# A change to a kernel

A Trainium2 kernel in raw Bass. Each change is traced through the code before it is run; then its result is given, and at the end why.

## The inputs

From the reference program:

~~~python
D_MODEL = 1024
BATCH = 1
SEQ = 512
DEPTH = 1
DEC_BATCH = 1
DEC_SEQ = 64
PAST_LEN = 256
CHUNK = 64
D_MIX = D_MODEL
D_CONV = 3 * D_MIX // 8
CONV_WIDTH = 3
D_POOL = D_MIX // 4
POOL_WINDOWS = (2, 4, 8, 16)
N_POOL_GROUPS = 4
POOL_GROUP = D_POOL // N_POOL_GROUPS
POOL_HIST = max(POOL_WINDOWS) - 1
D_SGU = D_MIX - D_CONV - D_POOL
SGU_HEADS = 4
SGU_HEAD_DIM = D_SGU // SGU_HEADS
SGU_LEN = 128
D_PROJ = 3 * D_CONV + D_POOL + 2 * D_SGU
SPLIT_POINTS = (D_CONV, 2 * D_CONV, 3 * D_CONV, 3 * D_CONV + D_POOL, 3 * D_CONV + D_POOL + D_SGU)
N_GROUPS = 4
EXPERTS_PER_GROUP = 8
N_EXPERTS = N_GROUPS * EXPERTS_PER_GROUP
TOP_K_FINE = 2
D_EXPERT = D_MODEL // 2
EPS = 1e-6
kernel_name = 'hybrid_conv_pool_sgu_hiermoe_stream_step'
_drawn_inputs = setup_inputs
def setup_inputs(seed: int = 0) -> dict:
    key = jax.random.key(seed)
    ks = jax.random.split(key, 24)
    f32 = jnp.float32
    nrm = lambda k, shape, s: (jax.random.normal(k, shape, f32) * s)
    return {
        'x_prompt': nrm(ks[0], (BATCH, SEQ, D_MODEL), 1.0),
        'x_sample': nrm(ks[1], (DEC_BATCH, DEC_SEQ, D_MODEL), 1.0),
        'state_conv': nrm(ks[2], (DEPTH, DEC_BATCH, CONV_WIDTH - 1, D_CONV), 1.0),
        'state_pool': nrm(ks[3], (DEPTH, DEC_BATCH, POOL_HIST, D_POOL), 1.0),
        'norm1_g': 1.0 + nrm(ks[4], (DEPTH, D_MODEL), 0.02),
        'w_in': nrm(ks[5], (DEPTH, D_MODEL, D_PROJ), D_MODEL ** -0.5),
        'conv_w': nrm(ks[6], (DEPTH, CONV_WIDTH, D_CONV), CONV_WIDTH ** -0.5),
        'pool_w': nrm(ks[7], (DEPTH, N_POOL_GROUPS, POOL_GROUP, POOL_GROUP), POOL_GROUP ** -0.5),
        'pool_scale': 1.0 + nrm(ks[8], (DEPTH, D_POOL), 0.02),
        'sgu_w': nrm(ks[9], (DEPTH, SGU_HEADS, SGU_LEN, SGU_LEN), SGU_LEN ** -0.5),
        'sgu_b': 1.0 + nrm(ks[10], (DEPTH, SGU_HEADS, SGU_LEN), 0.02),
        'w_out': nrm(ks[11], (DEPTH, D_MIX, D_MODEL), D_MIX ** -0.5),
        'norm2_g': 1.0 + nrm(ks[12], (DEPTH, D_MODEL), 0.02),
        'router_coarse_w': nrm(ks[13], (DEPTH, D_MODEL, N_GROUPS), D_MODEL ** -0.5),
        'router_coarse_b': nrm(ks[14], (DEPTH, N_GROUPS), 0.01),
        'router_fine_w': nrm(ks[15], (DEPTH, D_MODEL, N_EXPERTS), D_MODEL ** -0.5),
        'router_fine_b': nrm(ks[16], (DEPTH, N_EXPERTS), 0.01),
        'moe_w_gate': nrm(ks[17], (DEPTH, N_EXPERTS, D_MODEL, D_EXPERT), D_MODEL ** -0.5),
        'moe_w_up': nrm(ks[18], (DEPTH, N_EXPERTS, D_MODEL, D_EXPERT), D_MODEL ** -0.5),
        'moe_w_down': nrm(ks[19], (DEPTH, N_EXPERTS, D_EXPERT, D_MODEL), D_EXPERT ** -0.5),
        'final_norm_g': 1.0 + nrm(ks[20], (D_MODEL,), 0.02),
    }
def setup_inputs(seed=0):
    import zlib
    import numpy as np
    out = dict(_drawn_inputs(seed))
    spreads = {}
    factors = {'pool_scale': 15.471,
     'sgu_b': 11.641,
     'router_coarse_b': 11.887,
     'router_fine_b': 14.236,
     'final_norm_g': 25.744,
     'norm2_g': 5.523,
     'state_conv': 4.623}
    for name, (base, spread) in spreads.items():
        noise = np.random.default_rng([zlib.crc32(name.encode()), seed]).standard_normal(out[name].shape)
        drawn = base * np.exp(spread * noise) if base else spread * noise
        out[name] = __import__('jax').numpy.asarray(drawn.astype(out[name].dtype))
    for name, factor in factors.items():
        out[name] = (out[name] * factor).astype(out[name].dtype)
    return out
~~~

## The kernel

This version passes the check below. Parts that the changes do not touch are left out, as marked.

~~~python
import concourse.bass as bass
from concourse import mybir
from concourse.alu_op_type import AluOpType as ALU
F32 = mybir.dt.float32
BF16 = mybir.dt.bfloat16
F32R = mybir.dt.float32r
I32 = mybir.dt.int32
ACT = mybir.ActivationFunctionType
AX = mybir.AxisListType
P = 128
D = 1024
KD = D // P
# ... lines 13 to 23 left out
NG, EPG, NE = 4, 8, 32
# ... lines 25 to 40 left out
NSLOT = 3
# ... lines 42 to 79 left out
def build(nc, x_prompt, x_sample, state_conv, state_pool, norm1_g, w_in, conv_w, pool_w, pool_scale,
# ... lines 81 to 195 left out
    nblk = post("nblk", [P, 3, NE])
    t_o = post("t_o", [P, NOV, NE])
    at_k = post("at_k", [P, 5, NT * 2])
    t_k = post("t_k", [P, NT * 2, MAX_J])
    back = region(routing_at, where["zp"])
    y_hi = [back(f"y_hi{b}", [P, D // 2], F32R) for b in range(2)]
    y_lo = [back(f"y_lo{b}", [P, D // 2], F32R) for b in range(2)]
    home = [back(f"home{b}", [P, T], F32R) for b in range(2)]
    p1 = region(where["zp"], pool_end)
    cbuf = p1("cbuf", [P, 3, T])
    junk = nc.alloc_sbuf_tensor_at("junk", [P, D], F32, offset=where["win_a"])
    junk_last = nc.alloc_sbuf_tensor_at("junk_last", [P, D], F32, offset=where["mixT"])
    yconv = p1("yconv", [P, 3, YC])
    p2 = region(where["zp"], pool_end)
    hn2p = p2("hn2p", [P, 2, D])
    hn2T = [p2("hn2T_0", [P, KD, P]),
            nc.alloc_sbuf_tensor_at("hn2T_1", [P, KD, P], F32, offset=hn2T_at)]
    tri_b = p2("tri_b", [P, P], BF16)
    ones_b = p2("ones_b", [P, P], BF16)
    EARLY = 3
    RAW = 2
    t_g = p2("t_g", [P, NT, NG])
    Mb = p2("Mb", [P, NT + 1, NE], BF16)
    oh_g = p2("oh_g", [P, EARLY, NG])
    t_ge = p2("t_ge", [P, EARLY, NG, EPG])
    sel = p2("sel", [P, EARLY, EPG])
    t_e = p2("t_e", [P, EARLY, EPG])
    oh_k = p2("oh_k", [P, EARLY, 2, EPG])
    oh_both = p2("oh_both", [P, EARLY, EPG])
    p3 = region(where["zp"], pool_end)
    xg = p3("xg", [P, NSLOT, D // 2])
    onehot_s = p3("onehot_s", [P, NT * 2, 2, BLK], F32R)
    onehot_c = p3("onehot_c", [P, NT * 2, NOV])
    onehot_p = p3("onehot_p", [P, NT * 2, 3, NOV], F32R)
    third = region(where["onehot_s"], pool_end)
    y_hi.append(third("y_hi2", [P, D // 2], F32R))
    y_lo.append(third("y_lo2", [P, D // 2], F32R))
    home.append(third("home2", [P, T], F32R))
    xT_past = nc.alloc_sbuf_tensor_at("xT_past", [P, KD // 2, P], F32, offset=where["xg"])
    scaled_x = w1[SPARE][:, 0, 0:2, :].rearrange("p k f -> p (k f)")
    choices = memb[:].rearrange("p t k e -> p (t k) e")
    ps = nc.alloc_psum_tensor("ps", [P, 8, 512], F32)
    def con(name):
        a, b = CONSTS[name]
        return cst[:, a:b]
    ident = con("ident")
    sem = nc.alloc_semaphore
    consts_in, params_in, sguw_in, sgub_in = sem("consts_in"), sem("params_in"), sem("sguw_in"), sem("sgub_in")
    x_in = [sem(f"x_in{j}") for j in range(NT)]
    wi_in = {g: sem(f"wi_in_{g}") for g in "puchb"}
    wi_in_v = [sem(f"wi_in_v{i}") for i in range(4)]
    V_ROWS = [slice(i * KD // 4, (i + 1) * KD // 4) for i in range(4)]
    v_hi, v_lo, wi_hi_ready, wi_lo_ready = sem("v_hi"), sem("v_lo"), sem("wi_hi_ready"), sem("wi_lo_ready")
    hT_hi_ready, hT_lo_ready = sem("hT_hi_ready"), sem("hT_lo_ready")
    wo_hi_ready, wo_lo_ready, mix_hi_ready, mix_lo_ready = (sem("wo_hi_ready"), sem("wo_lo_ready"),
                                                            sem("mix_hi_ready"), sem("mix_lo_ready"))
    g1_in = sem("g1_in")
    poolw_in, router_in, wo_in, gf_in = (sem("poolw_in"), sem("router_in"),
                                                sem("wo_in"), sem("gf_in"))
    zeroed, tri_ready, rw_ready = sem("zeroed"), sem("tri_ready"), sem("rw_ready")
    g2p_in, pick_ready, picked, rows_taken = sem("g2p_in"), sem("pick_ready"), sem("picked"), sem("rows_taken")
    prm_ps, prm_ready, wm_ps, wm_ready = sem("prm_ps"), sem("prm_ready"), sem("wm_ps"), sem("wm_ready")
    hist_ready = sem("hist_ready")
    warm, std1, h_ready, hT_ps = sem("warm"), sem("std1"), sem("h_ready"), sem("hT_ps")
    v_ps, v_ready = sem("v_ps"), sem("v_ready")
    proj_ps, evac_act, evac_dve = sem("proj_ps"), sem("evac_act"), sem("evac_dve")
    sgu_ps, sgu_read, sgu_ready = sem("sgu_ps"), sem("sgu_read"), sem("sgu_ready")
    pooled_ready, pool_ps, pool_ready = sem("pooled_ready"), sem("pool_ps"), sem("pool_ready")
    st_ready, st_ps, st_rows, st_out = sem("st_ready"), sem("st_ps"), sem("st_rows"), sem("st_out")
    wo_ps, x2_ready, std2, hn2_ready = sem("wo_ps"), sem("x2_ready"), sem("std2"), sem("hn2_ready")
    hn2_out = [sem("hn2_out0"), sem("hn2_out1"), sem("hn2_out_last")]
    inv2 = sem("inv2")
    hn2T_ps, hn2T_ready, L_ps, L_ready = sem("hn2T_ps"), sem("hn2T_ready"), sem("L_ps"), sem("L_ready")
    gdiff_ready, gexp_ready, kdiff_ready, kexp_ready = (sem("gdiff_ready"), sem("gexp_ready"),
                                                        sem("kdiff_ready"), sem("kexp_ready"))
    memb_ready, pos_ps, onehot_ready, idx_ps, idx_ready, nov_ready = (
        sem("memb_ready"), sem("pos_ps"), sem("onehot_ready"), sem("idx_ps"), sem("idx_ready"),
        sem("nov_ready"))
    xg_zero, rows_in = sem("xg_zero"), sem("rows_in")
    w1_in = [[sem(f"w1_in{s}_{half}") for half in range(2)] for s in range(NSLOT)]
    wd_in = [sem(f"wd_in{s}") for s in range(NSLOT)]
    xg_in = [sem(f"xg_in{s}") for s in range(NSLOT)]
    w1_first, quarter_ps = sem("w1_first"), sem("quarter_ps")
    w1_last, wd_last, home_last = sem("w1_last"), sem("wd_last"), sem("home_last")
    w1_past, wd_past, xg_past = [sem(f"w1_past{half}") for half in range(2)], sem("wd_past"), sem("xg_past")
    idc_ready, idc_seen = sem("idc_ready"), sem("idc_seen")
    picks_ready, rows_ready, gates_ready, routed = (sem("picks_ready"), sem("rows_ready"), sem("gates_ready"),
                                                    sem("routed"))
    def block_sems(tag):
        return {name: sem(name + tag) for name in ("xT_ps", "xT_ready", "half_ps", "gu_ps", "silu_ready", "h_exp",
                                                   "hexT_ps", "hexT_ready", "dn_ps", "hi_ready", "lo_ready",
                                                   "home_ps", "added")}
    main, spill = block_sems(""), block_sems("_past")
    std3, rstd_ready, scaled, y_done = sem("std3"), sem("rstd_ready"), sem("scaled"), sem("y_done")
    out_ready = [sem(f"out_ready{j}") for j in range(NT)]
    dve_step, act_step = sem("dve_step"), sem("act_step")
    CHUNKS = [("p", 0), ("p", 1)] + [(g, q) for g in "uchb" for q in range(3)]
    NCH = len(CHUNKS)
    MIX_ORDER = (6, 7, 5, 3, 4, 0, 1, 2)
    WO_PIECES = ((1, 4, 6, 5), (1, 6, 8, 5), (0, 0, 2, 8), (0, 2, 4, 8), (0, 4, 6, 8), (0, 6, 8, 11), (1, 0, 2, 11),
                 (1, 2, 4, 11))
    WO_FIRST = 6
    nth = {ch: n for n, ch in enumerate(CHUNKS)}
    ON_ACT = "puc"
    WARM_START = (3, 1)
    def evacuated(eng, n):
        mine = CHUNKS[n][0] in ON_ACT
        count = sum((g in ON_ACT) == mine for g, _ in CHUNKS[:n + 1])
        eng.wait_ge(evac_act if mine else evac_dve, count)
    def pair(n):
        return 2 * (n % 2)
    halves = ((0, 0, HT), (1, HT, T))
    segs = ((0, 0, HT, 0, 0), (1, 0, SEQ - HT, HT, 0), (1, SEQ - HT, HT, SEQ, 1))
    def blocks_past(eng, before, body, after):
        eng.wait_ge(nov_ready, 1)
        count = eng.value_load(nov[0:1, 0:1], min_val=0, max_val=NOV)
        with eng.If(count > 0):
            before()
            with eng.Fori(0, count) as b:
                body(b)
            after(count)
    hn2_last = x_sb[P - DEC:P, NT - 1, :]
    LOGITS_BANK = (6, 7, 6, 3, 6)
    def rows_landed(n):
        return 16 * (n // NSLOT + (n % NSLOT > 0))
# ... lines 321 to 326 stand in the diff
    LAST_ORDER = (0, 1, 2, 3, 4)
    LAST_BANKS = (LOW, HIGH, (0, 1), (2, 3), LOW)
    def places_in_pair(p):
        return (LAST_ORDER, LAST_BANKS) if p == NPAIR - 1 else (ORDER, BANKS)
    SUMMED = 3
    def whole_row(j):
        a, b = LAST_BANKS[j]
        return ps[0:TOK[j], a:b + 1, :].rearrange("p b c -> p (b c)")
    def added_by(p, j):
        return p * NT + places_in_pair(p)[0].index(j) + 1
    with nc.Block() as block:
        @block.sync
        def _(sp):
            x_rows = [x_prompt[0, j * P:(j + 1) * P, :] for j in range(4)] + [x_sample[0]]
            wi_v = w_in[0].rearrange("(k p) n -> p k n", p=P)
            def load_wi_v(i):
                sp.dma_start(wi["v"][:, V_ROWS[i], :], wi_v[:, V_ROWS[i], COL_V:COL_V + D_SGU]).then_inc(wi_in_v[i], 16)
            def load_wi(g, a, n):
                sp.dma_start(wi[g][:], wi_v[:, :, a:a + n]).then_inc(wi_in[g], 16)
            def load_x(j):
                sp.dma_start(x_sb[0:TOK[j], j, :], x_rows[j]).then_inc(x_in[j], 16)
            load_x(0)
            sp.dma_start(gain[:], norm1_g[0:1, :].broadcast_to([P, D])).then_inc(g1_in, 16)
            sp.dma_start(cst[:], consts[:, 0:NKEPT]).then_inc(consts_in, 16)
            load_wi_v(0)
            load_wi_v(1)
            load_x(1)
            load_wi_v(2)
            load_wi_v(3)
            for j in range(2, NT):
                load_x(j)
            sp.dma_start(sguw[:], sgu_w[0].rearrange("h i j -> i h j")).then_inc(sguw_in, 16)
            sp.dma_start(prm[R_CW:R_PS, :], conv_w[0].rearrange("k (q p) -> (k q) p", p=P)).then_inc(params_in, 16)
            sp.dma_start(prm[R_PS:R_SC, :], pool_scale[0].rearrange("(q p) -> q p", p=P)).then_inc(params_in, 16)
            sp.dma_start(prm[R_SC:R_SP, :], state_conv[0, 0].rearrange("r (q p) -> (r q) p", p=P)).then_inc(params_in, 16)
            sp.dma_start(prm[R_SP:R_G2, :], state_pool[0, 0].rearrange("r (q p) -> (r q) p", p=P)).then_inc(params_in, 16)
            sp.dma_start(prm[R_G2:R_ALL, :], norm2_g[0].rearrange("(k p) -> k p", p=P)).then_inc(params_in, 16)
            load_wi("p", COL_P, D_POOL)
            load_wi("u", COL_U, D_SGU)
            for head in range(HEADS):
                for q in range(3):
                    a, b = max(head * HEAD_DIM, q * P), min((head + 1) * HEAD_DIM, (q + 1) * P)
                    if a < b:
                        sp.dma_start(bfull[a - q * P:b - q * P, q, :],
                                     sgu_b[0, head:head + 1, :].broadcast_to([b - a, P])).then_inc(sgub_in, 16)
            sp.wait_ge(zeroed, 2)
            for g in range(4):
                r, a = g // 2, 64 * (g % 2)
                sp.dma_start(pool_wbd[a:a + 64, r, a:a + 64], pool_w[0, g]).then_inc(poolw_in, 16)
            load_wi("c", COL_C, D_CONV)
            load_wi("h", COL_H, D_CONV)
            sp.wait_ge(h_ready, NT)
            sp.dma_start(gain[:], final_g.rearrange("(o d) -> o d", o=1).broadcast_to([P, D])).then_inc(gf_in, 16)
            sp.dma_start(rw[:, :, 0:NG], rc_w[0].rearrange("(k p) e -> p k e", p=P)).then_inc(router_in, 16)
            sp.dma_start(rw[:, :, NG:NG + NE], rf_w[0].rearrange("(k p) e -> p k e", p=P)).then_inc(router_in, 16)
            sp.dma_start(g2p[:], norm2_g[0].rearrange("(p k) -> p k", p=P)).then_inc(g2p_in, 16)
            sp.dma_start(rbias[:, 0:NG], rc_b[0:1, :].broadcast_to([P, NG])).then_inc(router_in, 16)
            sp.dma_start(rbias[:, NG:NG + NE], rf_b[0:1, :].broadcast_to([P, NE])).then_inc(router_in, 16)
            sp.wait_ge(v_ps, NT)
            load_wi("b", COL_B, D_CONV)
            sp.wait_ge(v_ready, NT)
            sp.dma_start(new_sgu_v[0, 0], v_sb[0:DEC, NT - 1, :]).then_inc(st_out, 16)
            gate_v = w_gate[0].rearrange("e (p k) f -> p e (k f)", p=P)
            up_v = w_up[0].rearrange("e (p k) f -> p e (k f)", p=P)
            down_v = w_down[0].rearrange("e (h p r) d -> p e h (r d)", p=P, r=2)
            def load_last_quarters(e, s):
                for k0, landed in ((KD // 2, w1_in[s][1]), (3 * KD // 4, w1_last)):
                    k = slice(k0, k0 + KD // 4)
                    for a in range(2):
                        sp.dma_start(w1[s][:, a:a + 1, k, :].rearrange("p a k f -> p a (k f)"),
                                     (gate_v, up_v)[a][:, bass.ds(e, 1), k.start * F:k.stop * F]).then_inc(landed, 16)
            def load_first_quarters(e, s):
                for i, freed in enumerate((quarter_ps, main["half_ps"])):
                    sp.wait_ge(freed, 1)
                    k = slice(i * KD // 4, (i + 1) * KD // 4)
                    for a in range(2):
                        sp.dma_start(w1[s][:, a:a + 1, k, :].rearrange("p a k f -> p a (k f)"),
                                     (gate_v, up_v)[a][:, bass.ds(e, 1), k.start * F:k.stop * F]
                                     ).then_inc((w1_first, w1_in[s][0])[i], 16)
            def load_gate_up(e, s, parts=(0, 1), halves=(0, 1), landed=None):
                for half in halves:
                    k = slice(half * (KD // 2), (half + 1) * (KD // 2))
                    for a in parts:
                        sp.dma_start(w1[s][:, a:a + 1, k, :].rearrange("p a k f -> p a (k f)"),
                                     (gate_v, up_v)[a][:, bass.ds(e, 1), k.start * F:k.stop * F]
                                     ).then_inc((landed or w1_in[s])[half], 16)
            def load_down(e, s, landed=None, second=None):
                for half in range(2):
                    sp.dma_start(wd[s][:, 2 * half:2 * half + 2, :].rearrange("p (o c) d -> p o (c d)", o=1),
                                 down_v[:, bass.ds(e, 1), half, :]
                                 ).then_inc(second if second and half else landed or wd_in[s], 16)
            sp.wait_ge(proj_ps, nth["u", 2] + 1)
            for half in range(2):
                sp.dma_start(wo[:, half, :, :], w_out[0, :, half * (D // 2):(half + 1) * (D // 2)].rearrange(
                    "(k p) n -> p k n", p=P)).then_inc(wo_in, 16)
            sp.wait_ge(st_rows, 2)
            sp.dma_start(new_conv_prompt[0, 0], conv_rows[0:2, :]).then_inc(st_out, 16)
            sp.dma_start(new_conv_sample[0, 0], conv_rows[2:4, :]).then_inc(st_out, 16)
            sp.dma_start(new_pool_prompt[0, 0], pool_rows[0:POOL_HIST, :]).then_inc(st_out, 16)
            sp.dma_start(new_pool_sample[0, 0], pool_rows[POOL_HIST:2 * POOL_HIST, :]).then_inc(st_out, 16)
            sp.wait_ge(st_out, 80)
            sp.wait_ge(proj_ps, NCH)
            sp.wait_ge(evac_dve, 6)
            load_gate_up(0, 0)
            load_down(0, 0)
            load_gate_up(2, 2, parts=(1,), halves=(0,))
            sp.wait_ge(wo_ps, NT)
            load_gate_up(1, 1, parts=(0,))
            load_down(1, 1)
            hn2_v = hn2_rows.rearrange("(t h) d -> t (h d)", h=2)
            def store_hn2(j):
                rows = hn2_last if j == NT - 1 else hn2p[0:TOK[j], j % 2, :]
                sp.wait_ge(hn2_ready, j + 1)
                sp.dma_start(hn2_v[j * P:j * P + TOK[j], :], rows).then_inc(hn2_out[2 if j == NT - 1 else j % 2], 16)
            def load_down_half(e, s, half):
                sp.dma_start(wd[s][:, 2 * half:2 * half + 2, :].rearrange("p (o c) d -> p o (c d)", o=1),
                             down_v[:, bass.ds(e, 1), half, :]).then_inc(wd_in[s], 16)
            store_hn2(0)
            sp.wait_ge(wo_ps, NT + 2)
            load_gate_up(2, 2, parts=(1,), halves=(1,))
            store_hn2(1)
            store_hn2(2)
            sp.wait_ge(wo_ps, NT + 4)
            load_down_half(2, 2, 0)
            sp.wait_ge(wo_ps, 2 * NT)
            load_gate_up(1, 1, parts=(1,), halves=(0,))
            store_hn2(3)
            load_gate_up(1, 1, parts=(1,), halves=(1,))
            load_gate_up(2, 2, parts=(0,))
            store_hn2(4)
            sp.wait_ge(L_ps, NT)
            load_down_half(2, 2, 1)
            sp.wait_ge(picks_ready, 2)
            sp.dma_start(row_ids[:], consts[:, NKEPT:NCONST]).then_inc(rows_in, 16)
            for n in range(NSLOT, NE):
                s, done = n % NSLOT, n - NSLOT + 1
                if n == NSLOT:
                    load_first_quarters(n, s)
                else:
# ... lines 466 to 472 stand in the diff
                sp.wait_ge(main["dn_ps"], done)
                load_down(n, s, second=wd_last if n == NE - 1 else None)
            def before_past():
                sp.wait_ge(main["dn_ps"], LAST)
            def block_past(b):
                sp.wait_ge(spill["dn_ps"], b + 1)
                e = sp.value_load(ovexp[0:1, bass.ds(b, 1)], min_val=0, max_val=NE - 1)
                load_gate_up(e, SPARE, landed=w1_past)
                load_down(e, SPARE, landed=wd_past)
            blocks_past(sp, before_past, block_past, nothing)
            y_tiles = [y_prompt[0, j * P:(j + 1) * P, :] for j in range(4)] + [y_sample[0]]
            for j in range(NT):
                sp.wait_ge(out_ready[j], 1)
                sp.dma_start(y_tiles[j], x_sb[0:TOK[j], j, :]).then_inc(y_done, 16)
            sp.wait_ge(y_done, 16 * NT)
        @block.gpsimd
        def _(pool):
            nc.gpsimd.memset(gated[:], 0.0).then_inc(zeroed, 1)
            nc.gpsimd.memset(pool_wbd[:], 0.0).then_inc(zeroed, 1)
            nc.gpsimd.memset(zc[:], 0.0).then_inc(zeroed, 1)
            nc.gpsimd.memset(zp[:], 0.0).then_inc(zeroed, 1)
            evacuated(pool, nth["p", 1])
            nc.gpsimd.tensor_copy(poolst[:, :, 0:POOL_HIST], zp[:, :, SEQ:SEQ + POOL_HIST])
            nc.gpsimd.tensor_copy(poolst[:, :, POOL_HIST:], zp[:, :, ZP - POOL_HIST:ZP]).then_inc(st_ready, 1)
            evacuated(pool, nth["h", 2])
            nc.gpsimd.tensor_copy(convst[:, :, 0:2], zc[:, :, SEQ:SEQ + CONV_HIST])
            nc.gpsimd.tensor_copy(convst[:, :, 2:4], zc[:, :, ZC - CONV_HIST:ZC]).then_inc(st_ready, 1)
            for par, tiles in enumerate((2, 2, 1)):
                pool.wait_ge(hn2_out[par], 16 * tiles)
            pool.wait_ge(xg_zero, 1)
            pool.wait_ge(idx_ready, 1)
            def gather(out, at, landed):
                nc.gpsimd.indirect_dma_start(
                    out=out, out_offset=None, in_=hn2_rows,
                    in_offset=bass.IndirectOffsetOnAxis(ap=at, axis=0),
                    bounds_check=2 * T - 1, oob_is_err=False).then_inc(landed, 16)
            for n in range(1, NE):
                s = n % NSLOT
                if n >= NSLOT:
                    pool.wait_ge(main["xT_ps"], n - NSLOT + 1)
                gather(xg[:, s, :], idx[:, n:n + 1], xg_in[s])
            def before_past():
                pool.wait_ge(idx_ready, 2)
                pool.wait_ge(main["xT_ps"], LAST)
            def block_past(b):
                pool.wait_ge(spill["dn_ps"], b + 1)
                nc.gpsimd.tensor_copy(idc_x[:], idx[:, bass.ds(NE + b, 1)]).then_inc(idc_ready, 1)
                pool.wait_ge(idc_ready, b + 1)
                pool.sem_inc(idc_seen, 1)
                gather(xg[:, SPARE, :], idc_x[:], xg_past)
            blocks_past(pool, before_past, block_past, nothing)
            pool.wait_ge(gf_in, 16)
            pool.wait_ge(main["added"], (NPAIR - 1) * NT + 1)
            nc.gpsimd.tensor_tensor(scaled_x, x_sb[:, 0, :], gain[:], ALU.mult).then_inc(scaled, 1)
        @block.scalar
        def _(act):
            steps = [0]
            def link(ins):
                steps[0] += 1
                ins.then_inc(act_step, 1)
                act.wait_ge(act_step, steps[0])
            def std(j, col, done, rows=None):
                n = TOK[j]
                out = hn2p[:, j % 2, :] if (col == 3 and j < NT - 1) else junk_of[col]
                link(nc.scalar.activation(out[0:n, :], x_sb[0:n, j, :] if rows is None else rows, ACT.Square,
                                          accum_out=small[0:n, col, j:j + 1]))
                nc.scalar.activation(small[0:n, col + 1, j:j + 1], small[0:n, col, j:j + 1], ACT.Sqrt,
                                     bias=small[0:n, 28, 0:1], scale=1.0 / D).then_inc(done, 1)
            junk_of = {0: junk, 3: junk_last, 6: xg[:].rearrange("p s d -> p (s d)")[:, 0:D]}
            def round_hT(j, halves=(0, 1)):
                n, t = TOK[j], slice(j * P, j * P + TOK[j])
                for h in halves:
                    act.wait_ge(hT_ps, 2 * j + h + 1)
                    nc.scalar.copy(hT_hi[:, 4 * h:4 * h + 4, t],
                                   ps[:, pair(j) + h, 0:4 * n].rearrange("p (k t) -> p k t", k=4)).then_inc(hT_hi_ready, 1)
            def take_v(j):
                act.wait_ge(v_ps, j + 1)
                nc.scalar.copy(v_sb[0:TOK[j], j, :], ps[0:TOK[j], 4 + j % 2, 0:D_SGU]).then_inc(v_ready, 1)
            def round_wi(n):
                if n >= NCH:
# ... lines 553 to 692 left out
            blocks_past(act, nothing, block_past, nothing)
# ... lines 694 to 710 left out
        def _(dve):
# ... lines 712 to 1076 left out
            def low_last(n, buf):
                ts(home[buf][:], row_ids[:], row_of[:, n:n + 1], None, ALU.is_equal).then_inc(home_last, 1)
# ... lines 1079 to 1136 left out
            blocks_past(dve, nothing, block_past, nothing)
# ... lines 1138 to 1157 left out
        def _(pe):
# ... lines 1159 to 1266 left out
            def output(half, *tiles, between=nothing):
# ... lines 1268 to 1274 left out
                for i, k in enumerate(MIX_ORDER):
# ... lines 1276 to 1287 left out
                    between(i)
# ... lines 1289 to 1314 left out
            def between(j):
# ... lines 1316 to 1321 left out
            for j in range(NT):
                output(1, j, between=between(j))
# ... lines 1324 to 1372 left out
            def transpose_x(S, s, landed, need):
                pe.wait_ge(landed, need)
                for c in range(KD // 2):
                    last = nc.tensor.transpose(ps[:, 0, c * P:(c + 1) * P], xg[:, s, c * P:(c + 1) * P], ident)
                last.then_inc(S["xT_ps"], 1)
            def gate_up(S, n, s, landed, need, xT=xT, between=nothing):
                pe.wait_ge(S["xT_ready"], n + 1)
                for k in range(KD):
                    if k % (KD // 2) == 0:
                        pe.wait_ge(landed[k // (KD // 2)], need)
                    lhs = xT[:, k % 4, 64 * (k // 4):64 * (k // 4) + 64]
                    for h in range(2):
                        last = mm(ps[64 * h:64 * h + 64, 1, :], lhs, w1[s][:, :, k, h * (F // 2):(h + 1) * (F // 2)],
                                  start=(k == 0), stop=(k == KD - 1))
                    if k == KD // 4 - 1 and S is main and n == 0:
                        last.then_inc(quarter_ps, 1)
                    if k == KD // 2 - 1:
                        last.then_inc(S["half_ps"], 1)
                    if k == KD - 1:
                        last.then_inc(S["gu_ps"], 1)
                    between(k)
            def transpose_act(S, n):
                pe.wait_ge(S["h_exp"], n + 1)
                for c in range(2):
                    last = nc.tensor.transpose(ps[:, 2, c * P:(c + 1) * P], hexp[:, c:F // 2:2], ident)
                last.then_inc(S["hexT_ps"], 1)
            def down(S, n, s, landed, need, last_half=None):
                pe.wait_ge(S["hexT_ready"], n + 1)
                pe.wait_ge(landed, need)
                for c in range(F // P):
                    if last_half and c == F // P // 2:
                        pe.wait_ge(last_half, 16)
                    lhs = hexT[:, c % 2, 64 * (c // 2):64 * (c // 2) + 64]
                    for h in range(2):
                        last = mm(ps[64 * h:64 * h + 64, 3, :], lhs, wd[s][:, c, h * 512:(h + 1) * 512],
                                  start=(c == 0), stop=(c == F // P - 1))
                last.then_inc(S["dn_ps"], 1)
            def send_home(S, bufs, j, banks, residual=False):
                n, t = TOK[j], slice(j * P, j * P + TOK[j])
                if residual:
                    for h in range(2):
                        mm(ps[0:n, banks[h], :], ident[0:n, 0:n], x_sb[0:n, j, h * (D // 2):(h + 1) * (D // 2)], start=True,
                           stop=False)
                steps = [(buf, y) for buf in bufs for y in (y_hi, y_lo)]
                for i, (buf, y) in enumerate(steps):
                    for h in range(2):
                        r = slice(64 * h, 64 * h + 64)
                        last = mm(ps[0:n, banks[h], :], home[buf][r, t], y[buf][r, :], start=(i == 0 and not residual),
                                  stop=(i == len(steps) - 1))
                last.then_inc(S["home_ps"], 1)
            def home_pair(p, j):
                if j == places_in_pair(p)[0][0]:
                    pe.wait_ge(main["lo_ready"], 2 * p + 2)
                if j >= 3:
                    pe.wait_ge(main["added"], added_by(p, j - 3))
                if p and j <= 1:
                    pe.wait_ge(main["added"], added_by(p - 1, j + 3))
                send_home(main, (2 * p % 3, (2 * p + 1) % 3), j, places_in_pair(p)[1][j])
            def last_sums():
                p, b_1, b_2 = NPAIR - 1, (NE - 2) % 3, (NE - 1) % 3
                def part(j, buf, y, start=False, stop=False):
                    n, t = TOK[j], slice(j * P, j * P + TOK[j])
                    for h in range(2):
                        r = slice(64 * h, 64 * h + 64)
                        last = mm(ps[0:n, LAST_BANKS[j][h], :], home[buf][r, t], y[buf][r, :], start=start, stop=stop)
                    if stop:
                        last.then_inc(main["home_ps"], 1)
                pe.wait_ge(main["added"], p * NT)
                for j in range(3):
                    part(j, b_1, y_hi, start=True)
                    part(j, b_1, y_lo)
                pe.wait_ge(home_last, 1)
                pe.wait_ge(main["hi_ready"], NE)
                for j in range(3):
                    part(j, b_2, y_hi)
                pe.wait_ge(main["lo_ready"], NE)
                for j in range(3):
                    part(j, b_2, y_lo, stop=True)
                for j in (3, 4):
                    if j == 4:
                        pe.wait_ge(main["added"], added_by(p, 0))
                    send_home(main, (b_1, b_2), j, LAST_BANKS[j], residual=True)
            def turn(n):
                p, second = n // 2 - 1, n % 2
# ... lines 1457 to 1463 stand in the diff
                        rows_of_places(6, 0, NE, onehot_v)
# ... lines 1465 to 1471 stand in the diff
                if n == 0:
                    pe.wait_ge(gates_ready, 1)
                    rows_of_places(6, NE, 2 * NE, onehot_g)
                if n == 1:
                    pe.wait_ge(onehot_ready, 4)
                    rows_of_places(5, 0, 3 * NOV, onehot_p)
                if n == NE - 1:
                    home_pair(p, 3)
                transpose_act(main, n)
                if n == NE - 1:
                    home_pair(p, 4)
                if p >= 0 and not second:
                    pe.wait_ge(main["added"], added_by(p, 2))
                if 0 < n < NE - 1:
                    transpose_x(main, (n + 1) % NSLOT, xg_in[(n + 1) % NSLOT], rows_landed(n + 1))
                if n == NE - 1:
                    down(main, n, s, wd_in[s], need - 16, last_half=wd_last)
                else:
                    down(main, n, s, wd_in[s], need)
                if n == 0:
                    transpose_x(main, 1, xg_in[1], rows_landed(1))
            transpose_x(main, 0, rows_taken, 1)
            for n in range(LAST):
                turn(n)
            def before_past():
                pe.sem_inc(spill["dn_ps"], 1)
                pe.wait_ge(main["added"], (LAST // 2 - 1) * NT)
                pe.wait_ge(main["xT_ready"], LAST + 1)
                pe.wait_ge(main["lo_ready"], LAST)
            def block_past(b):
                transpose_x(spill, SPARE, xg_past, 16 * b + 16)
                gate_up(spill, b, SPARE, w1_past, 32 * b + 32, xT_past)
                transpose_act(spill, b)
                down(spill, b, SPARE, wd_past, 32 * b + 32)
                pe.wait_ge(spill["lo_ready"], b + 1)
                for j in range(NT):
                    if j in (2, 3):
                        pe.wait_ge(spill["added"], b * NT + 2 * j - 3)
                    send_home(spill, (LAST % 3,), j, (LOW, HIGH)[j % 2])
            def after_past(count):
                pe.wait_ge(spill["added"], count * NT)
            blocks_past(pe, before_past, block_past, after_past)
            for n in range(LAST, NE):
                turn(n)
            last_sums()
_INS = ["x_prompt", "x_sample", "state_conv", "state_pool", "norm1_g", "w_in", "conv_w", "pool_w", "pool_scale",
        "sgu_w", "sgu_b", "w_out", "norm2_g", "router_coarse_w", "router_coarse_b", "router_fine_w",
        "router_fine_b", "moe_w_gate", "moe_w_up", "moe_w_down", "final_norm_g"]
_OUTS = [(1, SEQ, D), (1, DEC, D), (1, 1, CONV_HIST, D_CONV), (1, 1, POOL_HIST, D_POOL),
         (1, 1, CONV_HIST, D_CONV), (1, 1, POOL_HIST, D_POOL), (1, 1, DEC, D_SGU)]
def kernel(**inputs):
    import numpy as np
    import concourse.bacc as bacc
    from concourse.bass_utils import run_bass_kernel_spmd
    nc = bacc.Bacc("TRN2", target_bir_lowering=False, num_devices=1)
    arrays, args = {}, []
    for name in _INS:
        a = np.ascontiguousarray(inputs[name])
        arrays[f"in_{name}"] = a
        args.append(nc.dram_tensor(f"in_{name}", a.shape, mybir.dt.from_np(a.dtype), kind="ExternalInput").ap())
    arrays["in_constants"] = constant_tile()
    args.append(nc.dram_tensor("in_constants", (P, NCONST), F32, kind="ExternalInput").ap())
    for i, shape in enumerate(_OUTS):
        args.append(nc.dram_tensor(f"out_{i}", shape, F32, kind="ExternalOutput").ap())
    build(nc, *args)
    r = run_bass_kernel_spmd(nc, [arrays], core_ids=[0])
    return tuple(r.results[0][f"out_{i}"] for i in range(len(_OUTS)))
~~~

## The check

Each version is built for the chip and then run in the instruction-level simulator with its race detector on. The run must end, and the outputs must be finite and agree with the reference within bounds. A version can fail by a data race, a semaphore race, a deadlock, NaN or inf, wrong values, a read of memory that it has not written, or a refusal by the build. The simulator fills memory that was never written with NaN and refuses most reads of bytes that still belong to an earlier tile. The race detector takes semaphore waits and drains, with what follows from them, as order. Queue order serves between TensorE's matmuls and transposes, except in the row-tile case below; on another engine it does not order a compute instruction's write after an earlier compute instruction's read, whatever the distance. It also counts as data races, when nothing orders them, two engines on one PSUM bank and 32-partition quadrant, reads included; two matmuls from different row tiles of one tiling mode into one bank and quadrant; and two Pool instructions in which different Q7 cores both read or both write the same 16 partitions, the cores being counted from each operand's start partition. A wait on an engine's compute instruction covers its earlier compute instructions. Most reads of SBUF or PSUM bytes last written under another tensor's name are refused, padding included.

## Change 1, to the kernel above

~~~diff
--- before.py
+++ after.py
@@ -321,6 +321,7 @@
     def nothing(*_):
         return None
     NPAIR = NE // 2
+    BY_QUARTERS = NE - 4
     ORDER = (2, 0, 1, 3, 4)
     LOW, HIGH = (4, 5), (6, 7)
     BANKS = (LOW, HIGH, (0, 3), LOW, HIGH)
@@ -466,7 +467,7 @@
                     sp.wait_ge(main["half_ps"], done)
                     load_gate_up(n, s, halves=(0,))
                 sp.wait_ge(main["gu_ps"], done)
-                if n == NE - 1:
+                if n >= BY_QUARTERS:
                     load_last_quarters(n, s)
                 else:
                     load_gate_up(n, s, halves=(1,))
@@ -1457,7 +1458,7 @@
                 s, need = n % NSLOT, 32 * (n // NSLOT + 1)
                 def last_turn(k):
                     if k == 3 * KD // 4 - 1:
-                        pe.wait_ge(w1_last, 32)
+                        pe.wait_ge(w1_last, 32 * (n - BY_QUARTERS + 1))
                 def first_turn(k):
                     if k == 1:
                         pe.wait_ge(rows_ready, 1)
@@ -1465,7 +1466,7 @@
                 if n == NSLOT:
                     pe.wait_ge(w1_first, 32)
                 gate_up(main, n, s, w1_in[s], need,
-                        between=last_turn if n == NE - 1 else first_turn if n == 0 else nothing)
+                        between=last_turn if n >= BY_QUARTERS else first_turn if n == 0 else nothing)
                 if p >= 0 and n < NE - 1:
                     for j in ((2, 0, 1), (3, 4))[second]:
                         home_pair(p, j)
~~~

### Trace

1. The hunks in order.
   - Hunk 1 adds the Python constant `BY_QUARTERS = NE - 4` = 28.
   - Hunk 2 (SP queue): for n = 28..31 the second half of `w1[s]` is loaded by `load_last_quarters`, where before only n = 31 was. It touches `w1_in[s][1]` and `w1_last`.
   - Hunk 3 (PE): the wait in `last_turn` becomes `w1_last >= 32 * (n - BY_QUARTERS + 1)`, that is 32, 64, 96, 128 for n = 28, 29, 30, 31.
   - Hunk 4 (PE): `last_turn` is passed as `between` for n >= 28.

2. Names and shapes. `BY_QUARTERS` is set in `build` before both blocks use it. `load_last_quarters` takes k = 4..5 and k = 6..7, each for gate and up, so four DMAs of two rows of k. Together they write the same bytes as `load_gate_up(n, s, halves=(1,))`. Slots for 28, 29, 30, 31 are 1, 2, 0, 1. The operands have the form already used for n = 31, and no space is added.

3. Does `w1_in[s][1]` still reach its counts? `load_gate_up` with one half gives two DMAs, +32. `load_last_quarters` gives two DMAs for k = 4..5, also +32. For n = 28, slot 1, need is 32 * (9 + 1) = 320, from experts 1, 4, ..., 28: ten loads, 320. For n = 31 need is 352 from eleven loads. The counts match, so no hang arises here.

4. Does the late wait sit before its read? `between(k)` runs after the matmuls of k, and `k == 3 * KD // 4 - 1` is 5, so the wait precedes k = 6, the first read of the last quarter. k = 4 and 5 are behind `pe.wait_ge(landed[k // (KD // 2)], need)` at k = 4. Placement is right. In total `w1_last` gets 4 * 32 = 128, which the last wait needs, so every threshold is reachable.

5. Is the slot free when written? Before the quarters, SP does `sp.wait_ge(main["gu_ps"], done)` with done = n - 2. For n = 28 that is 26, meaning turn 25 (slot 1) has ended its gate and up matmuls. For n = 31 it is 29, turn 28 finished. Overwriting is ordered in both cases.

6. Can increments other than expert 28's meet the wait `w1_last >= 32` in turn 28? Expert 29's quarters are issued after `gu_ps >= 27` (turn 26 ended), and expert 30's after `gu_ps >= 28` (turn 27 ended). Both can precede turn 28's wait. The other SP waits for these experts, `half_ps` and `dn_ps` at `done`, concern turns 26 and 27 and say nothing of expert 28's last quarter. Expert 31 needs `gu_ps >= 29`, hence turn 28, and is excluded.

7. So at turn 28 up to 96 increments can be pending or posted on `w1_last`: 32 each from experts 28, 29 and 30. The value 32 may consist partly of expert 29's or 30's. Does issue on one SP queue order them? The Trainium skill, on DMA queues and completion order, says HWDGE completion is not FIFO per issuing engine. It also warns that two in-flight DMAs sharing one semaphore can satisfy a wait early, and asks for one semaphore per in-flight slot. Nothing here supplies that order.

8. The same at turn 29: threshold 64, with expert 30's 32 already able to arrive and expert 31's possible after turn 28. At turn 30, threshold 96, expert 31's increments can stand in for expert 30's. Only turn 31's 128 requires every increment. In the old version `w1_last` had a single user with 32 in all, so its wait was exact. The ordinary `w1_in[s]` is per slot, and the next load into a slot waits for the reader.

9. Consequence for data: the wait in turn 28 does not prove that `w1[1][:, :, 6:8, :]` has landed, so the matmuls of k = 6, 7 may race with the DMA. That follows from the ambiguous wait, which itself exists because expert 29 or 30 can be issued before turn 28's wait is met.

10. Weighing. Counts, slots, shapes and thresholds all hold, and no hang or refusal shows. The fault is `w1_last`, shared by up to three experts in flight with intermediate thresholds. The forecast is that the detector reports a semaphore race on `w1_last` around turn 28; a data race on `w1` is the derived, second possibility.

Verdict before the run: it fails with a semaphore race (chance of passing: 5 in 100).

### Result

The version failed with a semaphore race.

~~~text
SemaphoreRace: PE (I-5338) waits for semaphore $202 w1_last >= 32, which can be met by SP (I-489) (incremented it to 16), SP (I-490) (incremented it to 32) and also by SP (I-511) (incremented it to 80), SP (I-512) (incremented it to 96): on hardware the wait may pass after either.
~~~

## Trying a fix

Steps 6 to 8 found this. PE I-5338 is turn 28's wait `w1_last >= 32`; SP I-489 and I-490 bring expert 28's 16 and 32, while SP I-511 and I-512 bring 80 and 96, expert 30's. Each slot needs its own count.

~~~diff
--- before.py
+++ after.py
@@ -277,5 +277,6 @@
     xg_in = [sem(f"xg_in{s}") for s in range(NSLOT)]
     w1_first, quarter_ps = sem("w1_first"), sem("quarter_ps")
-    w1_last, wd_last, home_last = sem("w1_last"), sem("wd_last"), sem("home_last")
+    w1_last = [w1_first, sem("w1_last1"), sem("w1_last2")]
+    wd_last, home_last = sem("wd_last"), sem("home_last")
     w1_past, wd_past, xg_past = [sem(f"w1_past{half}") for half in range(2)], sem("wd_past"), sem("xg_past")
     idc_ready, idc_seen = sem("idc_ready"), sem("idc_seen")
@@ -392,5 +393,5 @@
             down_v = w_down[0].rearrange("e (h p r) d -> p e h (r d)", p=P, r=2)
             def load_last_quarters(e, s):
-                for k0, landed in ((KD // 2, w1_in[s][1]), (3 * KD // 4, w1_last)):
+                for k0, landed in ((KD // 2, w1_in[s][1]), (3 * KD // 4, w1_last[s])):
                     k = slice(k0, k0 + KD // 4)
                     for a in range(2):
@@ -1459,5 +1460,5 @@
                 def last_turn(k):
                     if k == 3 * KD // 4 - 1:
-                        pe.wait_ge(w1_last, 32 * (n - BY_QUARTERS + 1))
+                        pe.wait_ge(w1_last[s], 64 if n >= NE - 2 else 32)
                 def first_turn(k):
                     if k == 1:
~~~

Experts 28, 29 and 30 now count apart. Slot 1 reaches 32, then 64 for expert 31, issued after `gu_ps >= 29` and so after turn 28's wait. Slot 0 reuses `w1_first`, already 32 from expert 3 and waited for in turn 3, so expert 30 needs 64; slot 2 needs 32. The printed allocations place the last semaphore at 252, one higher. Exhausted semaphores or a hidden use of `w1_last` remain small risks. Chance of passing: 90 in 100.

The patched version passed the check.

The run confirms that the three counts remove the race and that one more semaphore fits; it was not made on a chip. The patch cures the fault: no wait is added, and the quarter loads stay in all four turns. It gives up only a semaphore, and the name `w1_first` now also covers expert 30's last quarter. No other printed place needs mending. The run did not test the reuse of `w1_first` apart from the new semaphores.

## Why change 1 failed

A wait for at least a count of DMA increments is safe from an increment that it did not count only if that increment is ordered after the wait, or after the increments that it counted. Before the change only n = 31 used `w1_last`, 32 in all, so its wait was exact. On a chip the matmuls could read stale weights: a passed wait would not prove that k = 6 and 7 of slot 1 had landed.

The trace in hindsight. Step 6 decided it: it compared SP's `gu_ps` thresholds with turn 28's wait and found that the quarters of experts 29 and 30 may already be issued, while expert 31's are excluded. Step 7 added that queue issue does not order completion.

The exclusion in step 6 also carries the patched version: expert 31 can share slot 1's semaphore with expert 28, because its quarters are issued after turn 28's wait. In the same way expert 30's come long after turn 3's wait on `w1_first`.

The message leaves open why expert 29's increments are not listed. The data race of step 9 was not reported; in the patched version each wait covers all the DMAs whose data it guards.

To carry over. When a semaphore that had one user gains several DMA users in a loop, check for each intermediate threshold whether a later user's increments are ordered after the wait, or after the increments that the wait counts. If they are ordered after neither, add that order or give the users in flight separate semaphores.
